# A change to a kernel

A Trainium2 kernel in raw Bass. Each change is traced through the code before it is run; then its result is given, and at the end why.

## The inputs

From the reference program:

~~~python
D_MODEL = 1024
BATCH = 1
SEQ = 512
DEPTH = 1
DEC_BATCH = 8
DEC_SEQ = 4
PAST_LEN = 256
PAGE_SIZE = 128
MIX_WIDTH = D_MODEL
ATTN_WIDTH = MIX_WIDTH // 2
SSM_WIDTH = MIX_WIDTH - ATTN_WIDTH
DIFF_HEAD_DIM = 64
N_DIFF_HEADS = ATTN_WIDTH // (2 * DIFF_HEAD_DIM)
SSM_GROUP = 16
N_SSM_GROUPS = SSM_WIDTH // SSM_GROUP
SSM_STATE = 64
N_MEM = 256
N_MEM_HEADS = 4
MEM_HEAD_DIM = D_MODEL // N_MEM_HEADS
D_FF = -(-8 * D_MODEL // (3 * 256)) * 256
IN_COLS = 3 * ATTN_WIDTH + SSM_WIDTH
Q_BLOCK = 128
RMS_EPS = 1e-6
DT_MIN = 1e-3
DT_MAX = 1e-1
kernel_name = "hybrid_diffattn_s5_memory_decoder_step"
~~~

The reference program's inputs, by name, type and shape:

~~~text
x_prompt: float32 [1, 512, 1024]
x_sample: float32 [8, 4, 1024]
mem_prompt: float32 [1, 256, 1024]
cache_k: float32 [1, 20, 128, 4, 128]
cache_v: float32 [1, 20, 128, 4, 128]
page_table: int32 [8, 2]
state_ssm_re: float32 [1, 8, 32, 64]
state_ssm_im: float32 [1, 8, 32, 64]
cache_mem_k: float32 [1, 8, 256, 4, 256]
cache_mem_v: float32 [1, 8, 256, 4, 256]
g_mix_pre: float32 [1, 1024]
g_mix_post: float32 [1, 1024]
w_in: float32 [1, 1024, 2048]
lam_q1: float32 [1, 64]
lam_k1: float32 [1, 64]
lam_q2: float32 [1, 64]
lam_k2: float32 [1, 64]
g_subln: float32 [1, 128]
ssm_lam_re: float32 [1, 32, 64]
ssm_lam_im: float32 [1, 32, 64]
ssm_log_dt: float32 [1, 32]
ssm_b_re: float32 [1, 32, 64, 16]
ssm_b_im: float32 [1, 32, 64, 16]
ssm_c_re: float32 [1, 32, 16, 64]
ssm_c_im: float32 [1, 32, 16, 64]
ssm_d: float32 [1, 32, 16]
w_glu: float32 [1, 512, 512]
g_ssm_out: float32 [1, 512]
w_out: float32 [1, 1024, 1024]
g_mem_pre: float32 [1, 1024]
g_mem_post: float32 [1, 1024]
g_mem_kv: float32 [1, 1024]
w_mq: float32 [1, 1024, 1024]
w_mk: float32 [1, 1024, 1024]
w_mv: float32 [1, 1024, 1024]
w_mo: float32 [1, 1024, 1024]
g_ffn_pre: float32 [1, 1024]
g_ffn_post: float32 [1, 1024]
w_gate: float32 [1, 1024, 2816]
w_up: float32 [1, 1024, 2816]
w_down: float32 [1, 2816, 1024]
~~~

## The kernel

This version passes the check below. Parts that the changes do not touch are left out, as marked.

~~~python
import math
import numpy as np
import concourse.bass as bass
from concourse import mybir
from concourse.alu_op_type import AluOpType as ALU
from contextlib import ExitStack
F32 = mybir.dt.float32
F32R = mybir.dt.float32r
I32 = mybir.dt.int32
ACT = mybir.ActivationFunctionType
AX_X = mybir.AxisListType.X
P = 128
D = 1024
KT = D // P
NP_TOK = 512
DB, DT = 8, 4
NS_TOK = DB * DT
TOK = NP_TOK + NS_TOK
HALF = TOK // 2
# ... lines 20 to 22 left out
NMEM, MH, MD = 256, 4, 256
NG, GH, SP_ = 32, 16, 64
CT_N = NG * SP_ // P
SF = NG * GH // P
BLK = 128
DFF = 2816
FT = DFF // P
# ... lines 30 to 35 stand in the diff
N_PAR_LOADS = 1 + 2 + 4 + 2 + 4 + 1
SLOPES = [2.0 ** (-8.0 * (h + 1) / NH) for h in range(NH)]
G_MIX_PRE, G_MIX_POST, G_MEM_PRE, G_MEM_POST, G_MEM_KV, G_FFN_PRE, G_FFN_POST = range(0, 56, 8)
G_SSM, SSM_D, G_SUB, LAM_RE, LAM_IM, N_PAR = 56, 60, 64, 65, 81, 97
ALIBI_W = NP_TOK
DEC_W = PAST + NS_TOK
def shape_tables():
    ident = np.eye(P, dtype=np.float32)
    ones = np.ones((P, P), np.float32)
# ... lines 45 to 48 left out
    dec = np.full((P, 2, DEC_W), NEG, np.float32)
# ... lines 50 to 59 left out
def build(nc, A, O):
# ... lines 61 to 66 left out
    S = sem
    base = [16512]
    def at(name, shape, dtype, off):
        return nc.alloc_sbuf_tensor_at(name, shape, dtype, offset=off)
# ... lines 71 to 74 left out
    TOKB = TOK * 4
    yT = at("yT", [P, KT, TOK], F32, take(KT * TOKB))
# ... lines 77 to 89 left out
    ident = at("ident", [P, P], F32, take(512))
    ones = at("ones", [P, P], F32, take(512))
    TMP = take(4 * TOKB)
    sq = at("sq", [P, 2, TOK], F32, TMP)
    tt = at("tt", [P, 2, TOK], F32, TMP + 2 * TOKB)
    W03 = at("W03", [P, 4, 512], F32, TMP)
    sqacc = at("sqacc", [P, TOK], F32, take(TOKB))
    rstd = at("rstd", [P, TOK], F32, take(TOKB))
    par = at("par", [P, N_PAR], F32, take(N_PAR * 4))
    small = at("small", [P, 64], F32, take(256))
# ... lines 100 to 102 left out
    B0 = take(2 * KT * TOKB)
    C0 = take(0)
    assert nc.sbuf_usable_end - C0 >= 2 * FT * TOKB, (nc.sbuf_usable_end - C0, 2 * FT * TOKB)
    x_hi = at("x_hi", [P, KT, TOK], F32R, B0)
    x_lo = at("x_lo", [P, KT, TOK], F32R, B0 + KT * TOKB)
    alibi = at("alibi", [P, NH, ALIBI_W], F32, B0)
    decb = at("decb", [P, 2, DEC_W], F32, B0 + 8192)
    a_s = at("a_s", [P, 2, 2, 512], F32, B0 + 10496)
# ... lines 111 to 118 stand in the diff
    v_new = at("v_new", [NS_TOK, 512], F32, C0 + 25600)
    vT = at("vT", [P, NH, TOK], F32, C0 + 27648)
    oT = at("oT", [P, NH, TOK], F32, C0 + 27648)
    uT = at("uT", [P, SF, TOK], F32, C0 + 36352)
# ... lines 123 to 153 left out
    qm = at("qm", [P, KT, TOK], F32, C0)
    m_p = at("m_p", [P, 2, NMEM], F32, C0 + 17408)
    m_pT = at("m_pT", [P, 2, 512], F32, C0 + 19456)
    dm_p = at("dm_p", [P, 2, NMEM], F32, C0 + 23552)
    dm_pT = at("dm_pT", [P, 2, 2, P], F32, C0 + 25600)
    KV_N = 3
    dm_kv = at("dm_kv", [P, KV_N, 2, D], F32, C0 + 61440)
    mkT = at("mkT", [P, KT, NMEM], F32, C0 + 45056)
    mv_tok = at("mv_tok", [P, 2, D], F32, C0 + 53248)
    mk_tok = at("mk_tok", [P, 2, D], F32, C0 + 34816)
    dm_kT = at("dm_kT", [P, KT, NMEM], F32, C0 + 34816)
    dm_o = at("dm_o", [P, 2, D], F32, C0 + 34816)
    dm_qz = at("dm_qz", [P, DB, KT, 32], F32, C0 + 86016)
    g_hi = at("g_hi", [P, FT, TOK], F32R, C0)
    g_lo = at("g_lo", [P, FT, TOK], F32R, C0 + FT * TOKB)
    pall = ctx.enter_context(nc.psum_tensor("pall", [P, 8, 512], F32))
    def bank(i):
        return pall[:, i, :]
    def banks(i):
        return pall[:, i:i + 2, :].rearrange("p a b -> p (a b)")[:, 0:TOK]
    def halves(i):
# ... lines 175 to 180 stand in the diff
        return A[name][0, k0 * P:(k0 + kts) * P, c0:c0 + cols].rearrange("(k p) c -> p k c", p=P)
    units = []
    def add_units(name, cols_list, kts=KT, cols=256):
        first = len(units)
# ... lines 185 to 194 left out
    U_FFN = len(units)
    assert U_FFN == 29
    PAIRS = DFF // 256
    U_DOWN = U_FFN + 2 * PAIRS
    DOWN_K = [(0, 8), (8, 8), (16, 6)]
    DOWN_C = D // 256
    N_UNITS = U_DOWN + DOWN_C * len(DOWN_K)
    J_W_IN = 0
    J_GLU = J_W_IN + 16
    J_OUT = J_GLU + 4
    J_MK = J_OUT + 8
    J_MV = J_MK + 8
    J_MQ = J_MV + 8
    J_MO = J_MQ + 8
    J_FFN = J_MO + 8
    J_DOWN = J_FFN + 4 * PAIRS
    assert J_FFN % 2 == 0 and J_DOWN % 2 == 0
    def used(n):
        if n <= U_OUT - 1:
# ... lines 214 to 227 stand in the diff
        return S("norm_" + what), n
    READS_RSTD = {"n2": counted("n1", "y", KT), "n3": (S("acc_out"), J_MO), "n4": counted("n3", "y", KT),
                  "n1": (S("subln_t"), NH)}
    parts_lo, LO_FFN = counted("n4", "lo", KT)
# ... lines 232 to 237 stand in the diff
    for u in range(2, 8):
        order.append(("main", u))
        order += [s5.pop(0), s5.pop(0)]
    for t, between in enumerate((("s5d_bu", 0), s5.pop(0), ("s5d_bu", 1), s5.pop(0), ("s5d_h", 0))):
        order += [("vtr", t), ("ktr", t), between]
    dec = []
# ... lines 244 to 262 left out
    while s5 or dec:
        for work in (s5, dec, dec):
            if work:
                order.append(work.pop(0))
        step += 1
        if step in s5d:
# ... lines 269 to 275 stand in the diff
    while att:
        attention()
# ... lines 278 to 291 stand in the diff
    def _(sp_eng):
        e = sp_eng
        def load_unit(n):
            dram, kts, cols = units[n]
            if n == U_GLU:
                e.wait_ge(S("dkT_full"), 2 * DB)
            elif n == U_GLU + 1:
                e.wait_ge(S("dv_done"), DB)
# ... lines 300 to 303 left out
        def store(dst, src):
            n_stores[0] += 1
            e.dma_start(dst, src).then_inc(stored, 16)
# ... lines 307 to 355 left out
        for kind, n in order:
# ... lines 357 to 408 left out
        def kv_load(i):
# ... lines 410 to 417 left out
            src = mk_view[i] if i < DB else mv_view[i - DB]
# ... lines 419 to 428 left out
        with e.Fori(0, PAIRS) as i:
            for s_, w in enumerate((gate, up)):
                slot = (U_FFN + s_) % 2
                e.wait_ge(w_lo_ready, i * 2 + (U_FFN + s_ - 1))
# ... lines 433 to 435 left out
        for n in range(U_DOWN, N_UNITS):
            c, (k0, kts) = (n - U_DOWN) // 3, DOWN_K[(n - U_DOWN) % 3]
            e.wait_ge(w_lo_ready, n - 1)
            e.dma_start(w_raw[:, n % 2, 0:kts * 256].rearrange("p (k c) -> p k c", k=kts),
# ... lines 440 to 452 stand in the diff
        e.wait_ge(stored, 16 * n_stores[0])
    @block.gpsimd
    def _(pool):
        e = pool
        def split_lo(n, kts, cols, i=None, per=0):
            off = 0 if i is None else i * per
            e.wait_ge(w_hi_ready, off + (n + 1))
            w = kts * cols
            e.tensor_tensor(w_lo[:, n % 2, 0:w], w_raw[:, n % 2, 0:w], w_hi[:, n % 2, 0:w].bitcast(F32), ALU.subtract)\
                .then_inc(w_lo_ready, 1)
        todo = [0]
        def lo_ahead(n):
            while todo[0] <= min(n, U_FFN - 1):
                _, kts, cols = units[todo[0]]
# ... lines 467 to 469 left out
        for kind, n in order:
            if kind == "main":
                lo_ahead(min(n + 1, U_GLU - 1))
# ... lines 473 to 482 stand in the diff
        e = act
        own = [0]
        def done(ins):
            own[0] += 1
            ins.then_inc(act_own, 1)
            e.wait_ge(act_own, own[0])
# ... lines 489 to 499 left out
        def hi_ahead(n):
            while todo[0] <= min(n, U_FFN - 1):
                _, kts, cols = units[todo[0]]
                split_hi(todo[0], kts, cols)
                todo[0] += 1
        def square_stats(name, src, tiles, ready):
            for k in range(tiles):
                for s_, v_ in ready(k):
                    e.wait_ge(s_, v_)
                if k >= 2:
                    e.wait_ge(*counted(name, "add", max(1, k - 2)))
                e.activation(sq[:, k % 2, :], src[:, k, :], ACT.Square, scale=(tiles * P) ** -0.5).then_inc(S("norm_sq"), 1)
        def gained(name, before, gbase, between=lambda k: None):
            for k in range(KT):
                if k:
                    between(k)
# ... lines 516 to 523 stand in the diff
                e.wait_ge(*READS_RSTD[name])
            e.activation(two(rstd[:]), halves(6), ACT.Sqrt, bias=small[:, EPS_COL:EPS_COL + 1]).then_inc(S("norm_root"), 1)
        def scaled_hi(name, hi, tiles, gcol):
            for k in range(tiles):
                e.wait_ge(S("norm_t"), k + 1)
                e.activation(hi[:, k, :], tt[:, k % 2, :], ACT.Copy, scale=gcol(k)).then_inc(S("norm_hi"), 1)
        def evac(j, dst, func=ACT.Copy, scale=1.0, n=HALF, full=None):
            e.wait_ge(acc_full, full or j + 1)
            src = acc(j) if n == HALF else bank(2 * (j % 2))[:, 0:n]
            e.activation(dst, src, func, scale=scale).then_inc(acc_out, 1)
# ... lines 534 to 544 left out
        def ma_tail(n):
            h, i = MATT[n]
            e.wait_ge(S("ma_pT"), n + 1)
            if i == 0 and h > 0:
                e.wait_ge(S("ma_pv"), 2 * h)
            e.activation(m_pT[:, :, i * P:(i + 1) * P], bank(6)[:, 0:NMEM].rearrange("p (a b) -> p a b", a=2), ACT.Copy)\
                .then_inc(S("ma_pTo"), 1)
        for t in range(5):
            rows = P if t < 4 else NS_TOK
# ... lines 554 to 570 left out
        for kind, n in order:
# ... lines 572 to 678 left out
            elif kind in ("mem_b", "mem_c"):
                for k in MEM_TILES[kind]:
                    e.wait_ge(S("mT_full"), k + 1)
                    e.activation(mn_hi[:, k, :], bank(6 + k % 2)[:, 0:NMEM], ACT.Copy,
                                 scale=par[:, G_MEM_KV + k:G_MEM_KV + k + 1]).then_inc(S("mn_hi"), 1)
            elif kind == "out":
                hi_ahead(U_OUT + n + 1)
                for m in range(2):
# ... lines 687 to 694 stand in the diff
                hi_ahead(U_MK + k // 2 + 1)
            if k == 0:
                e.wait_ge(acc_full, used(U_MK - 1))
# ... lines 698 to 703 left out
        gained("n2", "n1", G_MEM_PRE, lambda k: memory_tile(4 + k))
        root("n2")
        for k in range(12, 16):
            memory_tile(k)
        for g in range(4):
            e.wait_ge(S("mkt_full"), g + 1)
# ... lines 710 to 737 stand in the diff
                e.activation(dm_o[:, t, g * 512:(g + 1) * 512], bank(4 + 2 * t + g), ACT.Copy).then_inc(S("dmo_out"), 1)
        for n_ in range(4):
# ... lines 740 to 747 stand in the diff
        root("n4")
        with e.Fori(0, PAIRS) as i:
            split_hi(U_FFN + 1, KT, 256, i, 2)
            for m in range(2):
                e.wait_ge(acc_out, i * 4 + (J_FFN + m + 1))
                e.activation(tt[:, m, :], tt[:, m, :], ACT.Silu).then_inc(S("silu"), 1)
            split_hi(U_FFN + 2, KT, 256, i, 2)
            for m in range(2):
                e.wait_ge(S("gate_up"), i * 2 + (m + 1))
                e.activation(g_hi[:, bass.ds(i * 2 + m, 1), :], sq[:, m:m + 1, :], ACT.Copy).then_inc(S("g_hi_ready"), 1)
        for n in range(U_DOWN, N_UNITS):
            if n + 1 < N_UNITS:
                split_hi(n + 1, DOWN_K[(n + 1 - U_DOWN) % 3][1], 256)
# ... lines 761 to 776 stand in the diff
        own = [0]
        def done(ins):
            own[0] += 1
            ins.then_inc(dve_own, 1)
            e.wait_ge(dve_own, own[0])
        def mul(out, a, b):
            return e.tensor_tensor(out, a, b, ALU.mult)
        def add(out, a, b):
            return e.tensor_tensor(out, a, b, ALU.add)
        def sub(out, a, b):
            return e.tensor_tensor(out, a, b, ALU.subtract)
        def add_square(name, k):
            e.wait_ge(*counted(name, "sq", k + 1))
            if k == 1:
                add(sqacc[:], sq[:, 0, :], sq[:, 1, :]).then_inc(S("norm_add"), 1)
            else:
                e.wait_ge(*counted(name, "add", k - 1))
                add(sqacc[:], sqacc[:], sq[:, k % 2, :]).then_inc(S("norm_add"), 1)
        def sum_squares(name, tiles):
            for k in range(1, tiles):
                add_square(name, k)
        def make_rstd(name):
            e.wait_ge(*counted(name, "root", 1))
            done(e.reciprocal(rstd[:], rstd[:]))
        def split_scaled(name, src, lo, hi, tiles, gcol):
            def low(k):
                e.wait_ge(*counted(name, "hi", k + 1))
                e.scalar_tensor_tensor(out=lo[:, k, :], in0=tt[:, k % 2, :], scalar=gcol(k), in1=hi[:, k, :].bitcast(F32),
                                       op0=ALU.mult, op1=ALU.subtract).then_inc(S("norm_lo"), 1)
            for k in range(tiles):
                if k >= 2:
                    e.wait_ge(*counted(name, "lo", k - 1))
                mul(tt[:, k % 2, :], src[:, k, :], rstd[:]).then_inc(S("norm_t"), 1)
# ... lines 810 to 830 stand in the diff
        e.tensor_scalar(small[0:NS_TOK, 12:13], small[0:NS_TOK, 4:5], 1.0 / D, EPS, ALU.mult, ALU.add).then_inc(S("x_ms"), 1)
        e.wait_ge(S("x_root"), 1)
        e.reciprocal(small[:, 16:20], small[:, 8:12]).then_inc(S("x_rstd"), 1)
        e.reciprocal(small[0:NS_TOK, 20:21], small[0:NS_TOK, 12:13]).then_inc(S("x_rstd"), 1)
        e.wait_ge(S("par_full"), 1)
        e.tensor_copy(par[:], bank(0)[:, 0:N_PAR]).then_inc(S("par_ready"), 1)
# ... lines 837 to 840 left out
        def s5_carry(n):
            f, _ = S5_UNITS[n]
# ... lines 843 to 852 left out
        NM, L, R, MX = 28, 32, 36, 40
# ... lines 854 to 865 left out
        for kind, n in order:
# ... lines 867 to 1092 left out
            elif kind == "dot":
                t = n
                e.wait_ge(S("doT_full"), t + 1)
                for h in range(NH):
                    src = bank(7)[:, h * P:(h + 1) * P].rearrange("p (b r) -> p b r", b=4)[:, :, 4 * h:4 * h + 4]
# ... lines 1098 to 1123 left out
            elif kind == "mem_a":
                e.wait_ge(S("m_ss"), 2)
                e.tensor_scalar(small[:, 8:10], small[:, 0:2], 1.0 / D, EPS, ALU.mult, ALU.add).then_inc(S("m_ms"), 1)
                e.wait_ge(S("m_root"), 1)
                e.reciprocal(small[:, 16:18], small[:, 8:10]).then_inc(S("m_rstd"), 1)
            elif kind in ("mem_b", "mem_c"):
                for k in MEM_TILES[kind]:
# ... lines 1131 to 1139 stand in the diff
            mul(two(qm[:, k, :]), acc(J_MQ + k), two(rstd[:])).then_inc(acc_out, 1)
        e.memset(dm_qz[:], 0.0)
        e.wait_ge(acc_out, J_MO)
        done(e.tensor_copy(small[:, 50:51], small[:, 44:45]))
        for k in range(KT):
            h = k // 2
            e.tensor_copy(dm_qz[:, :, k, 4 * h:4 * h + 4], qm[:, k, NP_TOK:TOK].rearrange("p (b t) -> p b t", t=DT)).then_inc(S("dmqz"), 1)
        def ma_tail(n):
            h, i = MATT[n]
            o = n % 2
            e.wait_ge(S("ma_exp"), n + 1)
            done(e.reciprocal(small[:, R + o:R + o + 1], small[:, L + o:L + o + 1]))
            e.tensor_scalar(m_p[:, o, :], m_p[:, o, :], small[:, R + o:R + o + 1], None, ALU.mult).then_inc(S("ma_p"), 1)
        def ma_out(h):
            for d in range(2):
# ... lines 1155 to 1161 stand in the diff
            e.tensor_scalar(small[:, NM + o:NM + o + 1], small[:, MX + o:MX + o + 1], -MD ** -0.5, None, ALU.mult).then_inc(S("ma_max"), 1)
            if n >= 1:
                ma_tail(n - 1)
            if i == 1 and h >= 1:
# ... lines 1166 to 1179 stand in the diff
        for t in range(2):
            e.wait_ge(S("dmoT"), t + 1)
            for h in range(MH):
                src = pall[:, 2 * t:2 * t + 2, :].rearrange("p a b -> p (a b)")[:, 2 * h * P:(2 * h + 2) * P]\
                    .rearrange("p (d b r) -> p d b r", d=2, b=4)[:, :, :, 4 * h:4 * h + 4]
                cols = slice(NP_TOK + 16 * t, NP_TOK + 16 * t + 16)
                hi = x_hi[:, 2 * h:2 * h + 2, cols].rearrange("p d (b q) -> p d b q", b=4)
                lo = x_lo[:, 2 * h:2 * h + 2, cols].rearrange("p d (b q) -> p d b q", b=4)
                done(e.tensor_copy(hi, src))
# ... lines 1189 to 1195 stand in the diff
                e.wait_ge(acc_full, i * 4 + (J_FFN + m + 1))
                e.wait_ge(parts_lo, i * 2 + LO_FFN)
                mul(two(tt[:, m, :]), acc(m), two(rstd[:])).then_inc(acc_out, 1)
            for m in range(2):
                e.wait_ge(acc_full, i * 4 + (J_FFN + 2 + m + 1))
                mul(two(sq[:, m, :]), acc(m), two(rstd[:])).then_inc(acc_out, 1)
                e.wait_ge(acc_out, i * 4 + (J_FFN + 2 + m + 1))
                e.wait_ge(S("silu"), i * 2 + (m + 1))
                mul(sq[:, m, :], sq[:, m, :], tt[:, m, :]).then_inc(S("gate_up"), 1)
            for m in range(2):
# ... lines 1206 to 1214 stand in the diff
        mm = e.matmul
        def transposes_to(e_, dst, src, n, w, idt):
            for h in range(NH):
                ins = e_.transpose(dst[0:w, h * P:(h + 1) * P], src[:, h, n * P:n * P + w], idt[:])
            return ins
        def product(j, w_slot, cols, col, x_h, x_l, k_x, kts, first=True, last=True, k_off=0):
            if first and j >= 2:
                e.wait_ge(acc_out, j - 1)
# ... lines 1223 to 1234 left out
        def spread_sum(name):
            for a in range(2):
                ins = mm(halves(6)[:, a, :], ones[:], sqacc[:, a * HALF:(a + 1) * HALF], start=True, stop=True)
            ins.then_inc(S("norm_sum"), 1)
        def transposes(dst, srcs, rows=P):
            at_ = 0
            for src in srcs:
                w = src.shape[0]
                ins = e.transpose(dst[0:src.shape[1], at_:at_ + w], src, ident[0:w, 0:w])
                at_ += w
            return ins
# ... lines 1246 to 1293 left out
        for kind, n in order:
# ... lines 1295 to 1502 left out
        def ma_tail(n):
            h, i = MATT[n]
            e.wait_ge(S("ma_p"), n + 1)
            if n >= 1:
                e.wait_ge(S("ma_pTo"), n)
            transposes(bank(6), [m_p[:, n % 2, k * P:(k + 1) * P] for k in range(2)]).then_inc(S("ma_pT"), 1)
            if i == 3:
                e.wait_ge(S("ma_pTo"), n + 1)
                for d in range(2):
                    if h:
                        e.wait_ge(S("ma_o"), 2 * (h - 1) + d + 1)
                    for k in range(2):
                        c = (2 * h + d) * P
                        ins = mm(bank(d), mv_tok[:, k, c:c + P], m_pT[:, k, :], start=k == 0, stop=k == 1)
# ... lines 1517 to 1546 stand in the diff
        e.wait_ge(S("dm_pTo"), 2)
        for b in range(DB):
            t, rows = b // 4, slice(32 * (b % 4), 32 * (b % 4) + 32)
            i = DB + b
            e.wait_ge(S(f"kv_in{i % KV_N}"), 16 * (i // KV_N + 1))
# ... lines 1552 to 1556 left out
        for t in range(2):
            e.wait_ge(S("dmo_out"), 2 * t + 2)
            e.wait_ge(S("ma_o"), 8)
            flat = pall[:, 2 * t:2 * t + 2, :].rearrange("p a b -> p (a b)")
            transposes(flat, [dm_o[:, t, k * P:(k + 1) * P] for k in range(KT)]).then_inc(S("dmoT"), 1)
        e.wait_ge(S("dmx"), 8)
# ... lines 1563 to 1575 stand in the diff
                slot = (U_FFN + s_) % 2
                e.wait_ge(w_lo_ready, i * 2 + (U_FFN + s_ + 1))
                for m in range(2):
# ... lines 1579 to 1601 stand in the diff
         ("new_k_sample", (1, DB, DT, NH, 2 * HD)), ("new_v_sample", (1, DB, DT, NH, 2 * HD)),
         ("ssm_re_prompt", (1, 1, NG, SP_)), ("ssm_im_prompt", (1, 1, NG, SP_)),
         ("ssm_re_sample", (1, DB, NG, SP_)), ("ssm_im_sample", (1, DB, NG, SP_)),
         ("mem_k_prompt", (1, 1, NMEM, MH, MD)), ("mem_v_prompt", (1, 1, NMEM, MH, MD))]
def kernel(**inputs):
# ... lines 1607 to 1614 left out
    O = {name: nc.dram_tensor(f"out_{name}", shape, F32, kind="ExternalOutput").ap() for name, shape in _OUTS}
# ... lines 1616 to 1618 left out
~~~

## The check

Each version is built for the chip and then run in the instruction-level simulator with its race detector on. The run must end, and the outputs must be finite and agree with the reference within bounds. A version can fail by a data race, a semaphore race, a deadlock, NaN or inf, wrong values, a read of memory that it has not written, or a refusal by the build. The simulator fills memory that was never written with NaN and refuses most reads of bytes that still belong to an earlier tile.

## Change 1, to the kernel above

~~~diff
--- before.py
+++ after.py
@@ -30,6 +30,7 @@
 EPS = 1e-6
 LAM_INIT = 0.8 - 0.6 * math.exp(-0.3 * 0)
 NEG = -1e30
+Y_RSTD = 0
 EPS_COL = 51
 D_NM, D_L, D_R, D_MX = 52, 54, 56, 58
 N_ROW_LOADS = 12
@@ -111,8 +112,8 @@
     a_p = at("a_p", [P, 2, 512], F32, B0 + 18688)
     a_pT = at("a_pT", [P, 4, 512], F32, B0 + 22784)
     k_tok = at("k_tok", [P, 2, 512], F32, B0 + 22784)
-    z_ffn = at("z_ffn", [P, KT, TOK], F32, B0)
-    y_out = at("y_out", [P, 2, D], F32, B0 + KT * TOKB)
+    y_tok = at("y_tok", [P, 5, D], F32, B0)
+    zg = at("zg", [P, 2, TOK], F32, B0 + 5 * D * 4)
     qT = at("qT", [P, NH, TOK], F32, C0)
     kT = at("kT", [P, NH, TOK], F32, C0 + 8704)
     v_tok = at("v_tok", [P, 4, 512], F32, C0 + 17408)
@@ -175,6 +176,9 @@
         return pall[:, i:i + 2, 0:HALF]
     def acc(j):
         return halves(2 * (j % 2) + (4 if J_GLU <= j < J_GLU + SF else 0))
+    def y_banks(t):
+        b = (0, 2, 6, 0, 2)[t]
+        return pall[:, b:b + 2, :].rearrange("p a b -> p (a b)")
     def two(ap):
         return ap.rearrange("p (a b) -> p a b", a=2)
     def view(name, k0, kts, c0, cols):
@@ -214,14 +218,14 @@
             return J_W_IN + 2 * (n + 1) if n < U_GLU else J_OUT
         return J_OUT + 2 * (n - U_OUT + 1)
     NORMS = [("ssmn", SF), ("n1", KT), ("n2", KT), ("n3", KT), ("n4", KT), ("n5", KT)]
-    SPLIT, RESID = ("ssmn", "n2", "n4"), ("n1", "n3", "n5")
+    SPLIT, RESID = ("ssmn", "n2", "n4"), ("n1", "n3")
     def counted(name, what, n):
         before = NORMS[:[x for x, _ in NORMS].index(name)]
         if what in ("sq", "add"):
-            n += sum(t - (what == "add") for _, t in before)
+            n += sum(t - (what == "add") for x, t in before if what == "sq" or x != "n4")
         elif what in ("hi", "lo"):
             n += sum(t for x, t in before if x in SPLIT)
-        elif what == "y":
+        elif what in ("y", "r"):
             n += sum(t for x, t in before if x in RESID)
         else:
             n += len(before)
@@ -232,6 +236,7 @@
     S5_UNITS = [(f, k) for k in range(NP_TOK // BLK) for f in range(SF)]
     ATT = [(h, i) for h in range(NH) for i in range(4)]
     MATT = [(h, i) for h in range(MH) for i in range(4)]
+    KT_PER_BLOCK = 3
     MEM_TILES = {"mem_b": range(0, KT // 2), "mem_c": range(KT // 2, KT)}
     order = [("main", 0), ("par", 0), ("main", 1), ("mats", 0), ("xT", 0)]
     s5 = [(half, n) for n in range(16) for half in ("s5a", "s5b")]
@@ -269,7 +274,7 @@
             order.append(s5d[step])
         if step > max(s5d) and step % ATT_PERIOD != 1 and len(att) > ATT_LATE:
             attention()
-    for work in ("s5_end", "gelu", "glu", "ssm_sq", "mem_a", "ssm_t"):
+    for work in ("s5_end", "gelu", "glu", "ssm_sq", "ssm_t"):
         if att:
             attention()
         order.append((work, 0))
@@ -278,14 +283,27 @@
     order.append(("attp", 14))
     order += [("att_end", 0), ("attp", 15), ("subln", 0)]
     for u in range(4):
-        order += [("out", u)] + ([("mem_b", 0)] if u == 0 else [("mem_c", 0)] if u == 1 else [])
+        order.append(("out", u))
+        if u < 3:
+            order.append((("mem_a", "mem_b", "mem_c")[u], 0))
+    dec = []
+    for b in range(DB):
+        dec += [("kt", 4 * b + g) for g in range(4)] + [("ks", b)]
+    mem_order = []
+    for n in range(len(MATT)):
+        mem_order.append(("ma", n))
+        mem_order += dec[:KT_PER_BLOCK]
+        del dec[:KT_PER_BLOCK]
+        if n:
+            mem_order.append(("mt", n - 1))
+    mem_order += dec + [("ma_end", 0), ("mt", 15)]
     S5_BEFORE_DECODE = sum(k == "s5b" for k, _ in order[:order.index(("s5d_h", 0))])
     w_loaded = [S("w_loaded0"), S("w_loaded1")]
     w_hi_ready, w_lo_ready = S("w_hi_ready"), S("w_lo_ready")
     acc_full, acc_out = S("acc_full"), S("acc_out")
     consts_in, x_in, rows_in, par_in, mem_in = S("consts_in"), S("x_in"), S("rows_in"), S("par_in"), S("mem_in")
     stored = S("stored")
-    act_own, dve_own, pool_own, pe_own = S("act_own"), S("dve_own"), S("pool_own"), S("pe_own")
+    act_own, dve_own = S("act_own"), S("dve_own")
     n_stores = [0]
     block = ctx.enter_context(nc.Block())
     @block.sync
@@ -440,13 +458,11 @@
                         down[:, k0:k0 + kts, c * 256:(c + 1) * 256]).then_inc(w_loaded[n % 2], 16)
         out_y = O["y_prompt"].rearrange("b (t p) d -> (b t) p d", p=P)
         for t in range(5):
-            e.wait_ge(S("y_out_ready"), 4 * (t + 1))
+            e.wait_ge(S("y_ready"), t + 1)
             if t < 4:
-                e.dma_start(out_y[t], y_out[:, t % 2, :]).then_inc(S(f"y_stored{t % 2}"), 16)
+                store(out_y[t], y_tok[:, t, :])
             else:
-                e.dma_start(O["y_sample"].rearrange("b t d -> (b t) d"), y_out[0:NS_TOK, 0, :]).then_inc(S("y_stored0"), 16)
-        e.wait_ge(S("y_stored0"), 48)
-        e.wait_ge(S("y_stored1"), 32)
+                store(O["y_sample"].rearrange("b t d -> (b t) d"), y_tok[0:NS_TOK, t, :])
         e.wait_ge(S("k_stored0"), 48)
         e.wait_ge(S("k_stored1"), 32)
         e.wait_ge(S("mk_stored"), 16)
@@ -473,10 +489,14 @@
             elif kind == "gelu":
                 lo_ahead(U_GLU + 1)
         lo_ahead(U_FFN - 1)
+        split_lo(U_FFN, KT, 256)
+        for k in range(KT):
+            e.wait_ge(*counted("n3", "r", k + 1))
+            e.tensor_tensor(yT[:, k, :], yT[:, k, :], tt[:, k % 2, :], ALU.add).then_inc(S("norm_y"), 1)
         with e.Fori(0, PAIRS) as i:
-            for s_ in range(2):
+            for s_ in range(1, 3):
                 split_lo(U_FFN + s_, KT, 256, i, 2)
-        for n in range(U_DOWN, N_UNITS):
+        for n in range(U_DOWN + 1, N_UNITS):
             split_lo(n, DOWN_K[(n - U_DOWN) % 3][1], 256)
     @block.scalar
     def _(act):
@@ -516,8 +536,14 @@
                 e.wait_ge(*counted(before, "y", k + 1))
                 e.activation(x_hi[:, k, :], yT[:, k, :], ACT.Copy, scale=par[:, gbase + k:gbase + k + 1]).then_inc(S("norm_hi"), 1)
                 if k >= 2:
-                    e.wait_ge(*counted(name, "add", max(1, k - 2)))
+                    e.wait_ge(*(counted(name, "add", max(1, k - 2)) if name != "n4" else (S("n4_part"), k - 1)))
                 e.activation(sq[:, k % 2, :], yT[:, k, :], ACT.Square, scale=D ** -0.5).then_inc(S("norm_sq"), 1)
+        def evac_squared(name, full, j, k, dst, gbase):
+            e.wait_ge(acc_full, full)
+            if k >= 2:
+                e.wait_ge(*counted(name, "add", max(1, k - 2)))
+            e.activation(two(sq[:, k % 2, :]), acc(j), ACT.Square, scale=D ** -0.5).then_inc(S("norm_sq"), 1)
+            e.activation(two(dst), acc(j), ACT.Copy, scale=par[:, gbase + k:gbase + k + 1]).then_inc(acc_out, 1)
         def root(name):
             e.wait_ge(*counted(name, "sum", 1))
             if name in READS_RSTD:
@@ -687,8 +713,7 @@
                     k = 2 * n + m
                     if k == 0:
                         e.wait_ge(S("subln_lo"), 4)
-                    evac(J_OUT + k, two(z[:, k, :]))
-        square_stats("n1", z, KT, lambda k: [(acc_out, J_OUT + k + 1)])
+                    evac_squared("n1", J_OUT + k + 1, J_OUT + k, k, z[:, k, :], G_MIX_POST)
         root("n1")
         def memory_tile(k):
             if k % 2 == 0:
@@ -710,28 +735,28 @@
             e.activation(mk_tok[:, g // 2, (g % 2) * 512:(g % 2 + 1) * 512], bank(6 + g % 2), ACT.Copy).then_inc(S("mk_tok_ready"), 1)
         for n_ in range(4):
             hi_ahead(U_MQ + n_ + 1)
-        for n, (h, i) in enumerate(MATT):
-            e.wait_ge(S("ma_max"), n + 1)
-            if n >= 2:
-                e.wait_ge(S("ma_pT"), n - 1)
-            e.activation(m_p[:, n % 2, :], bank(4 + n % 2)[:, 0:NMEM], ACT.Exp, scale=MD ** -0.5,
-                         bias=small[:, 28 + n % 2:29 + n % 2], accum_out=small[:, 32 + n % 2:33 + n % 2]).then_inc(S("ma_exp"), 1)
-            if n >= 1:
-                ma_tail(n - 1)
-        ma_tail(15)
-        for b in range(DB):
-            for g in range(4):
-                e.wait_ge(S("dmT_pe"), 4 * b + g + 1)
-                if b == 0 and g == 0:
+        for kind, n in mem_order:
+            if kind == "ma":
+                e.wait_ge(S("ma_max"), n + 1)
+                if n >= 2:
+                    e.wait_ge(S("ma_pT"), n - 1)
+                e.activation(m_p[:, n % 2, :], bank(4 + n % 2)[:, 0:NMEM], ACT.Exp, scale=MD ** -0.5,
+                             bias=small[:, 28 + n % 2:29 + n % 2], accum_out=small[:, 32 + n % 2:33 + n % 2]).then_inc(S("ma_exp"), 1)
+            elif kind == "mt":
+                ma_tail(n)
+            elif kind == "kt":
+                b, g = n // 4, n % 4
+                e.wait_ge(S("dmT_pe"), n + 1)
+                if n == 0:
                     e.wait_ge(S("mk_stored"), 16)
-                if b > 0 and g == 0:
+                elif g == 0:
                     e.wait_ge(S("dms"), b)
-                e.activation(dm_kT[:, 2 * g:2 * g + 2, :], bank(6 + g % 2).rearrange("p (a b) -> p a b", a=2), ACT.Copy)\
+                e.activation(dm_kT[:, 2 * g:2 * g + 2, :], bank((7, 2)[g % 2]).rearrange("p (a b) -> p a b", a=2), ACT.Copy)\
                     .then_inc(S("dmT_out"), 1)
         for t in range(2):
-            e.wait_ge(S("dm_max"), t + 1)
-            e.activation(dm_p[:, t, :], bank(4 + t)[:, 0:NMEM], ACT.Exp, scale=MD ** -0.5, bias=small[:, 28 + t:29 + t],
-                         accum_out=small[:, 32 + t:33 + t]).then_inc(S("dm_exp"), 1)
+            e.wait_ge(S("dm_max"), 1)
+            e.activation(dm_p[:, t, :], bank(3)[:, t * NMEM:(t + 1) * NMEM], ACT.Exp, scale=MD ** -0.5,
+                         bias=small[:, D_NM + t:D_NM + t + 1], accum_out=small[:, D_L + t:D_L + t + 1]).then_inc(S("dm_exp"), 1)
         for t in range(2):
             for g in range(2):
                 e.wait_ge(S("dm_pv"), 4 * (t + 1))
@@ -740,8 +765,7 @@
             hi_ahead(U_MO + n_ + 1)
             for m in range(2):
                 k = 2 * n_ + m
-                evac(J_MO + k, two(z[:, k, :]))
-        square_stats("n3", z, KT, lambda k: [(acc_out, J_MO + k + 1)])
+                evac_squared("n3", J_MO + k + 1, J_MO + k, k, z[:, k, :], G_MEM_POST)
         root("n3")
         split_hi(U_FFN, KT, 256)
         gained("n4", "n3", G_FFN_PRE)
@@ -761,16 +785,14 @@
             c, part = (n - U_DOWN) // 3, (n - U_DOWN) % 3
             if part == 2:
                 for m in range(2):
-                    evac(J_DOWN + 2 * c + m, two(z_ffn[:, 2 * c + m, :]), full=used(n) - 1 + m)
-        square_stats("n5", z_ffn, KT, lambda k: [(acc_out, J_DOWN + k + 1)])
-        root("n5")
-        for t in range(5):
-            rows = P if t < 4 else NS_TOK
-            for g in range(4):
-                e.wait_ge(S("yt_full"), 4 * t + g + 1)
-                if t >= 2 and g == 0:
-                    e.wait_ge(S(f"y_stored{t % 2}"), 16 * (t // 2))
-                e.activation(y_out[0:rows, t % 2, g * 256:(g + 1) * 256], bank(4 + g)[0:rows, 0:256], ACT.Copy).then_inc(S("y_out_ready"), 1)
+                    k = 2 * c + m
+                    if k >= 2:
+                        e.wait_ge(S("zgT_full"), k - 1)
+                    evac_squared("n5", used(n) - 1 + m, J_DOWN + k, k, zg[:, k % 2, :], G_FFN_POST)
+        e.wait_ge(*counted("n5", "sum", 1))
+        e.activation(small[:, Y_RSTD:Y_RSTD + 4], bank(4)[:, 0:4], ACT.Sqrt, bias=small[:, EPS_COL:EPS_COL + 1]).then_inc(S("norm_root"), 1)
+        e.activation(small[0:NS_TOK, Y_RSTD + 4:Y_RSTD + 5], bank(4)[0:NS_TOK, 4:5], ACT.Sqrt,
+                     bias=small[0:NS_TOK, EPS_COL:EPS_COL + 1]).then_inc(S("norm_root"), 1)
     @block.vector
     def _(dve):
         e = dve
@@ -810,21 +832,10 @@
                 if k >= 1:
                     low(k - 1)
             low(tiles - 1)
-        def residual(name, src, gbase, following=None, gnext=0):
-            def parts(k):
-                e.wait_ge(*counted(following, "hi", k + 1))
-                e.scalar_tensor_tensor(out=x_lo[:, k, :], in0=yT[:, k, :], scalar=par[:, gnext + k:gnext + k + 1],
-                                       in1=x_hi[:, k, :].bitcast(F32), op0=ALU.mult, op1=ALU.subtract).then_inc(S("norm_lo"), 1)
-                if k >= 1:
-                    add_square(following, k)
-            for k in range(KT):
-                done(mul(tt[:, k % 2, :], src[:, k, :], rstd[:]))
-                e.scalar_tensor_tensor(out=yT[:, k, :], in0=tt[:, k % 2, :], scalar=par[:, gbase + k:gbase + k + 1],
-                                       in1=yT[:, k, :], op0=ALU.mult, op1=ALU.add).then_inc(S("norm_y"), 1)
-                if following and k >= 1:
-                    parts(k - 1)
-            if following:
-                parts(KT - 1)
+        def low_part(name, gbase, k):
+            e.wait_ge(*counted(name, "hi", k + 1))
+            e.scalar_tensor_tensor(out=x_lo[:, k, :], in0=yT[:, k, :], scalar=par[:, gbase + k:gbase + k + 1],
+                                   in1=x_hi[:, k, :].bitcast(F32), op0=ALU.mult, op1=ALU.subtract).then_inc(S("norm_lo"), 1)
         e.memset(small[:, EPS_COL:EPS_COL + 1], EPS).then_inc(S("eps_ready"), 1)
         e.wait_ge(S("x_ss"), 5)
         e.tensor_scalar(small[:, 8:12], small[:, 0:4], 1.0 / D, EPS, ALU.mult, ALU.add).then_inc(S("x_ms"), 1)
@@ -1131,9 +1142,20 @@
                     e.wait_ge(S("mn_hi"), k + 1)
                     e.scalar_tensor_tensor(out=mn_lo[:, k, :], in0=bank(6 + k % 2)[:, 0:NMEM], scalar=par[:, G_MEM_KV + k:G_MEM_KV + k + 1],
                                            in1=mn_hi[:, k, :].bitcast(F32), op0=ALU.mult, op1=ALU.subtract).then_inc(S("mn_lo"), 1)
-        sum_squares("n1", KT)
+            elif kind == "out":
+                for k in (2 * n, 2 * n + 1):
+                    if k:
+                        add_square("n1", k)
         make_rstd("n1")
-        residual("n1", z, G_MIX_POST, "n2", G_MEM_PRE)
+        for k in range(KT + 1):
+            if k < KT:
+                mul(tt[:, k % 2, :], z[:, k, :], rstd[:]).then_inc(S("norm_r"), 1)
+                e.wait_ge(*counted("n1", "r", k + 1))
+                add(yT[:, k, :], yT[:, k, :], tt[:, k % 2, :]).then_inc(S("norm_y"), 1)
+            if k:
+                low_part("n2", G_MEM_PRE, k - 1)
+                if k > 1:
+                    add_square("n2", k - 1)
         make_rstd("n2")
         for k in range(KT):
             e.wait_ge(acc_full, J_MQ + k + 1)
@@ -1155,7 +1177,10 @@
                 e.wait_ge(S("ma_pv"), 2 * h + d + 1)
                 done(e.tensor_copy(x_hi[:, 2 * h + d, 0:NP_TOK], bank(d)))
                 sub(x_lo[:, 2 * h + d, 0:NP_TOK], bank(d), x_hi[:, 2 * h + d, 0:NP_TOK].bitcast(F32)).then_inc(S("ma_o"), 1)
-        for n, (h, i) in enumerate(MATT):
+        for kind, n in mem_order:
+            if kind != "ma":
+                continue
+            h, i = MATT[n]
             o = n % 2
             e.wait_ge(S("ma_s"), n + 1)
             done(e.reduce_max(small[:, MX + o:MX + o + 1], bank(4 + o)[:, 0:NMEM], AX_X))
@@ -1166,14 +1191,13 @@
                 ma_out(h - 1)
         ma_tail(15)
         ma_out(3)
+        e.wait_ge(S("dms"), DB)
+        done(e.reduce_max(small[:, D_MX:D_MX + 2], bank(3).rearrange("p (t n) -> p t n", t=2), AX_X))
+        e.tensor_scalar(small[:, D_NM:D_NM + 2], small[:, D_MX:D_MX + 2], -MD ** -0.5, None, ALU.mult).then_inc(S("dm_max"), 1)
+        e.wait_ge(S("dm_exp"), 2)
+        done(e.reciprocal(small[:, D_R:D_R + 2], small[:, D_L:D_L + 2]))
         for t in range(2):
-            e.wait_ge(S("dms"), 4 * (t + 1))
-            done(e.reduce_max(small[:, MX + t:MX + t + 1], bank(4 + t)[:, 0:NMEM], AX_X))
-            e.tensor_scalar(small[:, NM + t:NM + t + 1], small[:, MX + t:MX + t + 1], -MD ** -0.5, None, ALU.mult).then_inc(S("dm_max"), 1)
-        for t in range(2):
-            e.wait_ge(S("dm_exp"), t + 1)
-            done(e.reciprocal(small[:, R + t:R + t + 1], small[:, L + t:L + t + 1]))
-            e.tensor_scalar(dm_p[:, t, :], dm_p[:, t, :], small[:, R + t:R + t + 1], None, ALU.mult).then_inc(S("dm_pr"), 1)
+            e.tensor_scalar(dm_p[:, t, :], dm_p[:, t, :], small[:, D_R + t:D_R + t + 1], None, ALU.mult).then_inc(S("dm_pr"), 1)
         for t in range(2):
             e.wait_ge(S("dm_pTf"), t + 1)
             e.tensor_copy(dm_pT[:, :, t, :], bank(6 + t)[:, 0:NMEM].rearrange("p (a b) -> p a b", a=2)).then_inc(S("dm_pTo"), 1)
@@ -1189,7 +1213,13 @@
                 sub(lo, src, hi.bitcast(F32)).then_inc(S("dmx"), 1)
         sum_squares("n3", KT)
         make_rstd("n3")
-        residual("n3", z, G_MEM_POST, "n4", G_FFN_PRE)
+        for k in range(KT + 2):
+            if k < KT:
+                if k >= 2:
+                    e.wait_ge(*counted("n3", "y", k - 1))
+                mul(tt[:, k % 2, :], z[:, k, :], rstd[:]).then_inc(S("norm_r"), 1)
+            if k >= 2:
+                low_part("n4", G_FFN_PRE, k - 2)
         make_rstd("n4")
         with e.Fori(0, PAIRS) as i:
             for m in range(2):
@@ -1206,9 +1236,24 @@
                 e.wait_ge(S("g_hi_ready"), i * 2 + (m + 1))
                 sub(g_lo[:, bass.ds(i * 2 + m, 1), :], sq[:, m:m + 1, :], g_hi[:, bass.ds(i * 2 + m, 1), :].bitcast(F32))\
                     .then_inc(parts_lo, 1)
-        sum_squares("n5", KT)
-        make_rstd("n5")
-        residual("n5", z_ffn, G_FFN_POST)
+        for c in range(DOWN_C):
+            for k in (2 * c, 2 * c + 1):
+                if k:
+                    add_square("n5", k)
+            for k in (2 * c, 2 * c + 1):
+                e.wait_ge(S("zgT_full"), k + 1)
+                b = 4 + 2 * (k % 2)
+                e.tensor_copy(y_tok[:, 0:4, k * P:(k + 1) * P], bank(b).rearrange("p (t c) -> p t c", t=4)).then_inc(S("zgT_out"), 1)
+                e.tensor_copy(y_tok[0:NS_TOK, 4, k * P:(k + 1) * P], bank(b + 1)[0:NS_TOK, 0:P]).then_inc(S("zgT_out"), 1)
+        e.wait_ge(*counted("n5", "root", 2))
+        e.reciprocal(small[:, Y_RSTD:Y_RSTD + 4], small[:, Y_RSTD:Y_RSTD + 4])
+        done(e.reciprocal(small[0:NS_TOK, Y_RSTD + 4:Y_RSTD + 5], small[0:NS_TOK, Y_RSTD + 4:Y_RSTD + 5]))
+        e.wait_ge(S("zgT_out"), 2 * KT)
+        for t in range(5):
+            rows = P if t < 4 else NS_TOK
+            e.wait_ge(S("yT_full"), t + 1)
+            e.scalar_tensor_tensor(out=y_tok[0:rows, t, :], in0=y_tok[0:rows, t, :], scalar=small[0:rows, Y_RSTD + t:Y_RSTD + t + 1],
+                                   in1=y_banks(t)[0:rows, :], op0=ALU.mult, op1=ALU.add).then_inc(S("y_ready"), 1)
     @block.tensor
     def _(pe):
         e = pe
@@ -1517,30 +1562,33 @@
                     ins.then_inc(S("ma_pv"), 1)
         e.wait_ge(acc_out, J_MO)
         e.wait_ge(S("mk_tok_ready"), 4)
-        for n, (h, i) in enumerate(MATT):
-            if n >= 2:
-                e.wait_ge(S("ma_exp"), n - 1)
-            for d in range(2):
-                ins = mm(bank(4 + n % 2)[:, 0:NMEM], qm[:, 2 * h + d, i * P:(i + 1) * P], mkT[:, 2 * h + d, :], start=d == 0, stop=d == 1)
-            ins.then_inc(S("ma_s"), 1)
-            if n >= 1:
-                ma_tail(n - 1)
-        ma_tail(15)
-        e.wait_ge(S("dmqz"), KT)
+        for kind, n in mem_order:
+            if kind == "ma":
+                h, i = MATT[n]
+                if n >= 2:
+                    e.wait_ge(S("ma_exp"), n - 1)
+                for d in range(2):
+                    ins = mm(bank(4 + n % 2)[:, 0:NMEM], qm[:, 2 * h + d, i * P:(i + 1) * P], mkT[:, 2 * h + d, :], start=d == 0, stop=d == 1)
+                ins.then_inc(S("ma_s"), 1)
+            elif kind == "mt":
+                ma_tail(n)
+            elif kind == "kt":
+                b, g = n // 4, n % 4
+                e.wait_ge(S(f"kv_in{b % KV_N}"), 16 * (b // KV_N + 1))
+                if n >= 2:
+                    e.wait_ge(S("dmT_out"), n - 1)
+                transposes(bank((7, 2)[g % 2]), [dm_kv[:, b % KV_N, t, (2 * g + k) * P:(2 * g + k + 1) * P] for k in range(2) for t in range(2)])\
+                    .then_inc(S("dmT_pe"), 1)
+            elif kind == "ks":
+                rows = slice(32 * (n % 4), 32 * (n % 4) + 32)
+                e.wait_ge(S("dmT_out"), 4 * n + 4)
+                if n == 0:
+                    e.wait_ge(S("dmqz"), KT)
+                for k in range(KT):
+                    ins = mm(bank(3)[rows, n // 4 * NMEM:(n // 4 + 1) * NMEM], dm_qz[:, n, k, :], dm_kT[:, k, :], start=k == 0, stop=k == KT - 1)
+                ins.then_inc(S("dms"), 1)
         e.wait_ge(S("ma_pTo"), 16)
         e.wait_ge(S("ma_exp"), 16)
-        for b in range(DB):
-            e.wait_ge(S(f"kv_in{b % KV_N}"), 16 * (b // KV_N + 1))
-            for g in range(4):
-                if b or g >= 2:
-                    e.wait_ge(S("dmT_out"), 4 * b + g - 1)
-                transposes(bank(6 + g % 2), [dm_kv[:, b % KV_N, t, (2 * g + k) * P:(2 * g + k + 1) * P] for k in range(2) for t in range(2)])\
-                    .then_inc(S("dmT_pe"), 1)
-            rows = slice(32 * (b % 4), 32 * (b % 4) + 32)
-            e.wait_ge(S("dmT_out"), 4 * b + 4)
-            for k in range(KT):
-                ins = mm(bank(4 + b // 4)[rows, 0:NMEM], dm_qz[:, b, k, :], dm_kT[:, k, :], start=k == 0, stop=k == KT - 1)
-            ins.then_inc(S("dms"), 1)
         for t in range(2):
             e.wait_ge(S("dm_pr"), t + 1)
             transposes(bank(6 + t), [dm_p[:, t, k * P:(k + 1) * P] for k in range(2)]).then_inc(S("dm_pTf"), 1)
@@ -1563,13 +1611,15 @@
         e.wait_ge(S("ma_o"), 8)
         for u in range(4):
             unit(U_MO + u, J_MO + 2 * u, KT, 256, x_hi, x_lo)
-        for name in ("n3", "n4"):
-            if name == "n3":
-                e.wait_ge(S("dmo_out"), 4)
-            else:
-                e.wait_ge(*counted("n3", "root", 1))
-            e.wait_ge(*counted(name, "add", KT - 1))
-            spread_sum(name)
+        e.wait_ge(S("dmo_out"), 4)
+        e.wait_ge(*counted("n3", "add", KT - 1))
+        spread_sum("n3")
+        e.wait_ge(*counted("n3", "root", 1))
+        for k in range(KT):
+            e.wait_ge(*counted("n4", "sq", k + 1))
+            for a in range(2):
+                ins = mm(halves(6)[:, a, :], ones[:], sq[:, k % 2, a * HALF:(a + 1) * HALF], start=k == 0, stop=k == KT - 1)
+            ins.then_inc(S("n4_part") if k < KT - 1 else S("norm_sum"), 1)
         e.wait_ge(*counted("n4", "lo", KT))
         with e.Fori(0, PAIRS) as i:
             for s_ in range(2):
@@ -1579,23 +1629,43 @@
                     j = 2 * s_ + m
                     e.wait_ge(acc_out, i * 4 + (J_FFN + j - 1))
                     product(m, slot, 256, m * P, x_hi, x_lo, 0, KT).then_inc(acc_full, 1)
+        def zg_transposes(c):
+            for k in (2 * c, 2 * c + 1):
+                e.wait_ge(acc_out, J_DOWN + k + 1)
+                if k >= 2:
+                    e.wait_ge(S("zgT_out"), 2 * (k - 1))
+                b = 4 + 2 * (k % 2)
+                for t in range(4):
+                    e.transpose(bank(b)[:, t * P:(t + 1) * P], zg[:, k % 2, t * P:(t + 1) * P], ident[:])
+                e.transpose(bank(b + 1)[0:NS_TOK, 0:P], zg[:, k % 2, NP_TOK:TOK], ident[:]).then_inc(S("zgT_full"), 1)
         for n in range(U_DOWN, N_UNITS):
             c, part = (n - U_DOWN) // 3, (n - U_DOWN) % 3
             k0, kts = DOWN_K[part]
             if n == U_DOWN:
                 e.wait_ge(parts_lo, LO_FFN + FT)
             unit(n, J_DOWN + 2 * c, kts, 256, g_hi, g_lo, k0, part == 0, part == 2)
+            if part == 0 and c:
+                zg_transposes(c - 1)
+        zg_transposes(DOWN_C - 1)
+        def y_transposes(t):
+            w = P if t < 4 else NS_TOK
+            for k in range(KT):
+                ins = e.transpose(y_banks(t)[0:w, k * P:(k + 1) * P], yT[:, k, t * P:t * P + w], ident[:])
+            ins.then_inc(S("yT_full"), 1)
+        y_transposes(0)
         e.wait_ge(*counted("n5", "add", KT - 1))
-        spread_sum("n5")
-        e.wait_ge(*counted("n5", "y", KT))
+        e.wait_ge(S("zgT_out"), 2 * KT - 2)
         for t in range(5):
             w = P if t < 4 else NS_TOK
-            for g in range(4):
-                if t:
-                    e.wait_ge(S("y_out_ready"), 4 * (t - 1) + g + 1)
-                for k in range(2):
-                    ins = e.transpose(bank(4 + g)[0:w, k * P:(k + 1) * P], yT[:, 2 * g + k, t * P:t * P + w], ident[:])
-                ins.then_inc(S("yt_full"), 1)
+            ins = mm(bank(4)[0:w, t:t + 1], sqacc[:, t * P:t * P + w], ones[:, 0:1], start=True, stop=True)
+        ins.then_inc(S("norm_sum"), 1)
+        e.wait_ge(acc_out, J_DOWN + KT)
+        y_transposes(1)
+        e.wait_ge(S("zgT_out"), 2 * KT)
+        y_transposes(2)
+        for t in (3, 4):
+            e.wait_ge(S("y_ready"), t - 2)
+            y_transposes(t)
     ctx.close()
 _OUTS = [("y_prompt", (1, NP_TOK, D)), ("y_sample", (DB, DT, D)),
          ("new_k_prompt", (1, 1, NP_TOK, NH, 2 * HD)), ("new_v_prompt", (1, 1, NP_TOK, NH, 2 * HD)),
~~~

### Trace

1. Hunks in order.
   - Constant `Y_RSTD = 0`, i.e. columns 0 to 4 of `small`.
   - `y_tok` at B0 and `zg` at B0+20480 replace `z_ffn` and `y_out`.
   - `y_banks(t)` gives bank pairs 0,2,6,0,2.
   - `counted`: n5 leaves RESID, "add" skips n4, and "r" is new.
   - `mem_a` moves after `("out",0)`. `mem_order` interleaves memory attention with decode key transposes.
   - SP stores y from `y_tok` on `y_ready`.
   - Pool does `split_lo(U_FFN)` early, then the n3 residual adds, and its loops shift by one.
   - ACT gets `evac_squared`, the `n4_part` wait, decode keys in banks 7/2, scores in bank 3, and a new ending.
   - DVE gets `low_part`, the n1 and n3 loops, one joint decode max, and the final y.
   - PE gets mem_order, the n4 sum from `sq`, `zg_transposes` and `y_transposes`.

2. Counts. n1 has "r" and "y" 1..8, and n3 has 9..16. norm_y is incremented by DVE in n1 and by Pool in n3. Could a wait be met by either? Pool's first n3 add waits norm_r 9, which DVE issues after its eighth n1 norm_y, so the two runs are ordered. "add" gives 7 for each of n1, n2, n3 and none for n4; n5 continues from there. "sq" counts n4's eight. norm_sum: n4 increments it only at k=7, so n5 sum is 6. norm_root for n5 is 5+2=7 and ACT increments it twice. All agree.

3. Out phase. ACT k=0,1 write sq[0], sq[1] without an add wait; k=0 first waits `subln_lo` 4. DVE at `("out",0)` runs `add_square("n1",1)`, which ACT k=2 needs (`add` 1). At `("out",1)` DVE runs 2 and 3, so k=4 (add 2) and k=5 (add 3) proceed. At k=7 ACT needs add 5, which comes at `("out",2)`. mem_a sits after out 0 on every engine alike, so there is no crossing. ACT's scratch for the memory squares in mem_a is in left-out lines; nothing printed places it on `sq`. `evac_squared` reads acc twice and increments acc_out on the second read. The ScalarE queue is strict FIFO (the Trainium skill, PSUM page), so PE overwrites after both.

4. Values. z = acc·g, sq = acc²/D, then y += z·rstd. This equals the former (z·rstd)·g.

5. n1 loop on DVE. `mul` into tt, wait r, add into yT, then `low_part(k-1)` and `add_square("n2", k-1)`. ACT at n2 k=7 needs add 5, given by DVE's iteration k=6, which needs only hi 6 and sq 6. No cycle. root("n2") waits norm_y 8, which follows all reads of rstd.

6. n3 across three engines. DVE k=0,1 write tt[0], tt[1]. k=2 waits n3 "y" 1, the Pool add that read tt[0]; k=7 waits 6. `low_part("n4",0)` waits hi 1, which ACT gives after y 1. ACT k=2 waits n4_part 1; PE gives it after reading sq[0]; k=7 waits 6, the k=5 matmul, which freed sq[1]. PE waits root n3 before overwriting banks 6,7. Does Pool block? `split_lo(U_FFN)` needs w_hi 30, which ACT's `split_hi(U_FFN)` gives before `gained`. That in turn needs the SP load, whose wait is w_lo 28. Closed. Pool's operands yT and tt are both SBUF fp32, legal. The half sums go to separate banks 6 and 7, so interleaved start flags do not clear one another.

7. Pool FFN loop. First trip takes units 30, 31; the last (i=10) takes 50 and 51 = U_DOWN, with width 8·256, the same as DOWN_K[0]. It then resumes at 52. ACT splits `U_FFN + 1`, `U_FFN + 2` and later n+1, the same order. PE's first trip needs w_lo 30, done before the loop.

8. mem_order. 40 decode entries at 3 per block end at n=13. PE kt n waits `dmT_out` n-1: n=2 waits 1, n=31 waits 30. ACT kt 4b waits `dms` b, which PE issues before that transpose. PE ks b waits dmT_out 4b+4. ACT's exp n waits ma_pT n-1, from PE's mt n-2 in the earlier block. DVE's `ma_out(h-1)` at i=1 needs PE mt(4h-1), done in block 4h. PE and ACT share one sequence, so no cycle forms. The body of `kv_load` is left out; its slot waits cannot be checked.

9. Banks there. Scores in 4/5, pT in 6, keys in 7/2, decode scores in 3, PV in 0/1. Banks 2 and 3 were last read for qm, closed by `e.wait_ge(acc_out, J_MO)`; bank 7 by `mk_tok_ready` 4. dm_kT overlays mk_tok, and ACT's n==0 waits mk_stored.

10. Bank 3 holds two t halves. ks(4) starts in quadrant 0 and clears written bits of the whole bank in that quadrant. Does ks(0) lose data? The PSUM page says bits clear, not data, and each ks runs its eight matmuls without another group in that bank, so ks(0) is already final. DVE reads after `dms` 8, ACT after dm_max. Columns 52..59 are inside `small` and clear of 51.

11. Afterwards PE reuses 6 and 7 (ma_pTo 16, ks(7) implies dmT_out 32), 4/5 (ma_exp 16), and 2/3 for dmoT: bank 3's last read is dm_exp, before dm_pr. Closed.

12. Down phase. y_tok takes 20480 bytes and zg ends at 24832 of B0's 34816. Both overlay x_hi/x_lo, whose last PE reads precede the down units. sq is rewritten only after acc_full, and PE waited `parts_lo` LO_FFN+FT, so DVE's g_lo reads are over. zg k=2 waits zgT_full 1, k=7 waits 6. PE transposes c-1 after part 0 of c, before ACT's part 2 needs them. Banks 4/5, 6/7 are reused at k on zgT_out 2(k-1). DVE c=1 runs adds 2,3 before c=2's k=4 needs add 2. No cycle.

13. Ending. zg_transposes(3) waited acc_out J_DOWN+8, so banks 0..3 are free for `y_transposes(0)` and `(1)`. zgT_out 14 means k=6 left banks 4,5 while k=7 uses 6,7, so the column sums in bank 4 collide with nothing. Each is one matmul with start, so earlier columns keep data. Column 4 is written and read on 32 partitions only. zgT_out 16 frees 6,7 for t=2; t=3 waits y_ready 1 (banks 0,1), t=4 waits 2.

14. DVE's final operation has one SBUF and one PSUM tensor input, with fp32 output to SBUF: legal. Its y_tok data is covered by zgT_out 16 and the reciprocals by `done`. yT_full is counted per t. SP stores separate t rows, and `stored` is waited in full. The removed y_stored waits concerned only the stores from the two-slot y_out.

15. No fault was found in the printed lines. The riskiest new access is Pool's yT/tt add between DVE and ACT, closed by `counted("n3", "y", k - 1)` on DVE and by the norm_y wait in `gained`. The remaining doubt lies in hidden mem_a scratch and kv_load waits. The forecast is a pass.

Verdict before the run: it passes the check (chance of passing: 82 in 100).

### Result

The version passed the check.

## Why change 1 passed

A near version failed with a data race:

~~~text
PsumBankConflict: PSUM bank conflict (core 0): Activation READ(pall) and the earlier DVE READ(pall) both use PSUM bank 3, partitions 0-31, and nothing orders them: the earlier instruction is DVE instruction #911 and engine Activation is only synchronized with DVE instructions through #910.
Prior Instruction I-3430 : DVE TensorReduce wait:S[dms]>=8 out=[dt.float32@small_69_set+59:[[64, 128], [1, 1]]] in=[dt.float32@pall_set+1792:[[4096, 128], [1, 256]]] op=AluOpType.max axis=AxisListType.X  update:S[dve_own]++1
[cut]
~~~

From that version to this one (the hunks that bear on the fault; 12 others are left out):

~~~diff
--- before.py
+++ after.py
@@ -746,5 +755,5 @@
                     .then_inc(S("dmT_out"), 1)
         for t in range(2):
-            e.wait_ge(S("dm_max"), t + 1)
+            e.wait_ge(S("dm_max"), 1)
             e.activation(dm_p[:, t, :], bank(3)[:, t * NMEM:(t + 1) * NMEM], ACT.Exp, scale=MD ** -0.5,
                          bias=small[:, D_NM + t:D_NM + t + 1], accum_out=small[:, D_L + t:D_L + t + 1]).then_inc(S("dm_exp"), 1)
@@ -1189,12 +1192,10 @@
         ma_tail(15)
         ma_out(3)
+        e.wait_ge(S("dms"), DB)
+        done(e.reduce_max(small[:, D_MX:D_MX + 2], bank(3).rearrange("p (t n) -> p t n", t=2), AX_X))
+        e.tensor_scalar(small[:, D_NM:D_NM + 2], small[:, D_MX:D_MX + 2], -MD ** -0.5, None, ALU.mult).then_inc(S("dm_max"), 1)
+        e.wait_ge(S("dm_exp"), 2)
+        done(e.reciprocal(small[:, D_R:D_R + 2], small[:, D_L:D_L + 2]))
         for t in range(2):
-            e.wait_ge(S("dms"), 4 * (t + 1))
-            done(e.reduce_max(small[:, D_MX + t:D_MX + t + 1], bank(3)[:, t * NMEM:(t + 1) * NMEM], AX_X))
-            e.tensor_scalar(small[:, D_NM + t:D_NM + t + 1], small[:, D_MX + t:D_MX + t + 1], -MD ** -0.5, None, ALU.mult)\
-                .then_inc(S("dm_max"), 1)
-        for t in range(2):
-            e.wait_ge(S("dm_exp"), t + 1)
-            done(e.reciprocal(small[:, D_R + t:D_R + t + 1], small[:, D_L + t:D_L + t + 1]))
             e.tensor_scalar(dm_p[:, t, :], dm_p[:, t, :], small[:, D_R + t:D_R + t + 1], None, ALU.mult).then_inc(S("dm_pr"), 1)
         for t in range(2):
~~~

Bank 3 holds both halves of the decode scores, so a DVE read of one half and an ACT read of the other meet in the same bank and the same 32-partition quadrants. The PSUM page gives the rule: any two engines on one bank and quadrant conflict, reads against reads and disjoint columns included. The message applies it to partitions 0-31.

In the near version DVE ran `reduce_max` per `t`, each followed by its own `dm_max` increment, and ACT waited `t + 1`. The named DVE read waits dms>=8 and reads from offset 1792, which is 3·512 + 256, the second half of bank 3. It writes column 59, `D_MX + 1`. ACT was ordered only through #910, likely the first `dm_max` increment. The cut ACT read is likely the first Exp.

Here one `reduce_max` over `bank(3).rearrange("p (t n) -> p t n", t=2)` runs inside `done`. The only `dm_max` increment follows it, and ACT waits `e.wait_ge(S("dm_max"), 1)`. No later DVE instruction reads bank 3 until `dmoT`. PE writes that bank for `dmoT` only after `dm_pr`, and `dm_pr` comes after `dm_exp` 2. Both Exp reads are therefore ordered on each side. The n3 adds on Pool are held by norm_r and norm_y.

The trace in hindsight. The forecast was right. Step 10 decided it: "DVE reads after `dms` 8, ACT after dm_max", with step 11 adding that dm_exp precedes dm_pr. It did not ask whether the two engines' reads of different halves can collide, which is the risk that failed in the near version; the waits it names do close it. Step 15 instead ranked Pool's yT/tt add as riskiest; that add is closed as steps 2 and 6 say. Steps 3 and 15 left mem_a's scratch open, and steps 8 and 15 kv_load's slot waits. The pass settles both for the simulator only; the chip was not run.

To carry over. When two score halves are packed into one PSUM bank, check that every read by one engine is finished before the semaphore that lets another engine read either half, since disjoint columns and read-only access do not prevent a bank conflict.
